# A change to a kernel

A Trainium2 kernel in raw Bass. Each change is traced through the code before it is run; then its result is given, and at the end why.

## The inputs

From the reference program:

~~~python
D_MODEL = 1024
BATCH = 1
SEQ = 512
DEPTH = 2
A_HEADS = 8
A_HEAD_DIM = 64
A_V_DIM = 2 * A_HEAD_DIM
A_WIDTH = A_HEADS * A_V_DIM
B_HEADS = 8
B_QK_DIM = 64
B_V_DIM = 128
B_WIDTH = B_HEADS * B_V_DIM
CONV_WIDTH = 4
CHUNK = 64
Q_BLOCK = 128
ROPE_THETA = 10000.0
EPS = 1e-6
NEG_INIT = -1e30
SPLITS = (
    A_HEADS * 2 * A_HEAD_DIM,
    A_HEADS * 2 * A_HEAD_DIM,
    A_WIDTH,
    A_WIDTH,
    2 * B_HEADS * B_QK_DIM,
    B_WIDTH,
    B_HEADS,
    B_HEADS,
    B_WIDTH,
    B_WIDTH,
    D_MODEL,
    D_MODEL,
)
D_IN = sum(SPLITS)
RET_HEADS = 4
RET_QK_DIM = 128
RET_V_DIM = 256
RET_CHUNK = 128
SB_HEADS = 8
SB_HEAD_DIM = 128
SB_BLOCK = 128
D_FF = 4 * D_MODEL
ROPE_BASE = 10000.0
NORM_EPS = 1e-6
GN_EPS = 1e-5
RET_QK = RET_HEADS * RET_QK_DIM
RET_V = RET_HEADS * RET_V_DIM
SB_W = SB_HEADS * SB_HEAD_DIM
IN_SIZES = (RET_QK, RET_QK, RET_V, RET_V, SB_W, SB_W, SB_W, D_MODEL, D_MODEL)
D_IN_2 = RET_QK * 2 + RET_V * 2 + SB_W * 3 + D_MODEL * 2
def setup_inputs(seed=0):
    out = dict(first_inputs(seed))
    for name, value in second_inputs(seed + 1).items():
        if name != "x":
            out[name + "_2"] = value
    return out
def setup_inputs(seed=0):
    import zlib
    import numpy as np
    out = dict(_drawn_inputs(seed))
    spreads = {}
    factors = {'q_norm_g': 6.205,
     'k_norm_g': 5.398,
     'attn_norm_g': 3.233,
     'conv_b': 5.672,
     'igate_b': 64.0,
     'mlstm_norm_g': 7.953,
     'g_mix_2': 2.984,
     'g_final_2': 7.397,
     'g_mlp_2': 3.921}
    for name, (base, spread) in spreads.items():
        noise = np.random.default_rng([zlib.crc32(name.encode()), seed]).standard_normal(out[name].shape)
        drawn = base * np.exp(spread * noise) if base else spread * noise
        out[name] = __import__('jax').numpy.asarray(drawn.astype(out[name].dtype))
    for name, factor in factors.items():
        out[name] = (out[name] * factor).astype(out[name].dtype)
    return out
~~~

## The kernel

This version passes the check below. Parts that the changes do not touch are left out, as marked.

~~~python
import math
from contextlib import ExitStack, contextmanager
import numpy as np
import concourse.bass as bass
from concourse import mybir
F32 = mybir.dt.float32
F32R = mybir.dt.float32r
BF16 = mybir.dt.bfloat16
I32 = mybir.dt.int32
ACT = mybir.ActivationFunctionType
ALU = mybir.AluOpType
AX_X = mybir.AxisListType.X
P = 128
D = 1024
S = 512
DEPTH = 2
KT = D // P
TB = S // P
# ... lines 19 to 22 left out
B_HEADS, B_DK, B_DV = 8, 64, 128
AQ, AK, AV, AZ, BQK, BV, BO, BZ, GA1, GB1 = (KT * i for i in range(10))
GATES = 6 * D
R_HEADS, R_DK, R_DV = 4, 128, 256
# ... lines 27 to 29 left out
SOFF = [0, 512, 1024, 896]
# ... lines 31 to 34 left out
RING = 4
# ... lines 36 to 101 left out
    def at(self, name, more=0, div=1, times=1):
        v = (self.n.get(name, 0) + more) // div * times
        for reg, per in self.terms:
            k = per.get(name, 0)
            assert k % div == 0, (name, k, div)
            if k:
                v = reg * (k // div * times) + v
        return v
# ... lines 110 to 142 left out
class Memory:
    def __init__(self, nc, ctx):
# ... lines 145 to 257 left out
        self.va0 = place.put("va0", [P, TB, B_DV + 4])
        self.va1 = place.put("va1", [P, TB, B_DV + 4])
        self.e0 = place.put("e0", [P, TRI])
        self.hs = place.put("hs", [P, TB, B_DV])
        self.h_sq = place.put("h_sq", [P, TB, B_DV])
# ... lines 263 to 278 left out
        self.rvT0 = place.put("rvT0", [P, S])
        self.rvT1 = place.put("rvT1", [P, S])
        self.rv_hi = place.put("rv_hi", [P, TB, R_DV], F32R)
        self.dec = place.put("dec", [P, S])
        self.rg0 = place.put("rg0", [P, S])
        self.rg1 = place.put("rg1", [P, S])
        self.stq_lo = place.put("stq_lo", [P, S], F32R)
        self.sv_lo = place.put("sv_lo", [P, TB, S_DH], F32R)
        self.rv_lo = place.put("rv_lo", [P, TB, R_DV], F32R)
        self.sw_hi = place.put("sw_hi", [P, TRI], F32R)
        low = place.cursor
        self.sw_lo = place.put("sw_lo", [P, TRI], F32R)
        place = Region(nc, low, o_rest)
        self.rq_cos = place.put("rq_cos", [P, S])
        self.rk_cos = place.put("rk_cos", [P, S])
        place = Region(nc, o_u + 4 * S * 4, o_rest)
        self.ro = place.put("ro", [P, TB, R_DV])
        place = Region(nc, o_u + 8 * S * 4, o_rest)
        self.left = place.put("left", [P, TRI])
        place = Region(nc, o_a, o_w)
        self.up_hi = place.put("up_hi", [P, 16, S], F32R)
        self.up_lo = place.put("up_lo", [P, 16, S], F32R)
        place = Region(nc, o_u, o_rest)
        self.m0 = place.put("m0", [P, S])
        self.m1 = place.put("m1", [P, S])
        self.mm0 = place.put("mm0", [P, S])
        self.mm1 = place.put("mm1", [P, S])
        place = Region(nc, o_u, o_rest)
        self.yq_lo = place.put("yq_lo", [P, S], F32R)
        self.yk_lo = place.put("yk_lo", [P, S], F32R)
        self.yq_hi = place.put("yq_hi", [P, S], F32R)
        self.yk_hi = place.put("yk_hi", [P, S], F32R)
        place = Region(nc, o_u + 4 * S * 4, o_rest)
        self.rq_lo = place.put("rq_lo", [P, S], F32R)
        self.rk_lo = place.put("rk_lo", [P, S], F32R)
        self.rq_hi = place.put("rq_hi", [P, S], F32R)
        self.rk_hi = place.put("rk_hi", [P, S], F32R)
        self.va, self.e = [self.va0, self.va1], [self.e0, self.e1]
        self.rvT, self.rg = [self.rvT0, self.rvT1], [self.rg0, self.rg1]
        self.m, self.mm = [self.m0, self.m1], [self.mm0, self.mm1]
        self.bank = [ctx.enter_context(nc.psum_tensor(f"bank{i}", [P, 512], F32)) for i in range(8)]
SEMAPHORES = """
raw_in0 raw_in1 raw_in2 raw_in3 acc_free0 acc_free1 split out_ready out_done used w_step pv_done h_ready
misc_free xn_ready xT_done sq_ready ss_done vT_ready vT_done qk_ready scores_done rows_begun score1_done a_ready p_ready turned
v_ready aT_ready on_ready oT_done wif_ready gates_done rows_ready erow_ready pe_step rowsT_done row_in
hs_ready row_out bqk_ready bs_done bvT_ready bvT_done bw_ready bv_ready bpv_done bon_ready boT_done sk_ready
z_done svT_ready svT_done om_ready w_ready wT_done sw_hi_ready sw_ready sv_ready so_free so_done rvT_ready rvT_done rqk_ready
rs_done rw_ready rv_ready rpv_done ro_ready roT_done branch_a branch_b u_ready col_in ident_in masks_ready up_ready
act_step x_done gain_in rms_ready h_hi_ready prm_in rstd_ready max_ready o_rstd_ready f_in row_ln_ready
rows_m_ready bsig_ready pcol_ready e_ready b_rstd_ready gate_ready og_ready sA_ready sB_ready mask_in
pos_in angles_ready sin_ready lam_sum lam_exp rot_q_in rot_k_in sig_ready yq_ready yk_ready zg_ready table_in
# ... lines 330 to 336 stand in the diff
    with ctx:
        m = Memory(nc, ctx)
        rows = nc.dram_tensor("rows", (B_HEADS // 2, 2 * S), F32, kind="Internal").ap()
        s = {name: ctx.enter_context(nc.semaphore(name)) for name in SEMAPHORES}
        x_in = [s[f"x_in{b}"] for b in range(TB)]
        raw_in = [s[f"raw_in{i}"] for i in range(RING)]
        acc_free = [s["acc_free0"], s["acc_free1"]]
        acc = [m.bank[0], m.bank[1]]
# ... lines 345 to 351 stand in the diff
        order = (3, 2, 1, 0)
        halves = ((3, 2), (1, 0))
        turn = [m.bank[2][:, 0:512], m.bank[4][:, 0:384], m.bank[6][:, 0:384]]
        pairs = ((1, 3), (3, 2), (2, 1), (0, 0))
        pv = m.bank[3]
        xb = [m.bank[2 + i] for i in range(TB)]
        turned = [[m.bank[6], m.bank[2]], [misc, m.bank[3]], [m.bank[6], m.bank[4]], [m.bank[3], m.bank[2]]]
        angles_turned, rows_turned = m.bank[5], m.bank[2]
        x_rows = t["x"].rearrange("b (t p) d -> p (b t) d", p=P)
        block = ctx.enter_context(nc.Block())
        @block.sync
        def _(sp):
            at = Place(sp)
            def panel(w, l, n):
                slot = at.slot(RING)
                sp.wait_ge(s["used"], at.at("panel", 1))
                sp.dma_start(m.raw[:, slot], t[w][bass.ds(l, 1), bass.ds(n, 1)].squeeze(0).squeeze(0)
                             ).then_inc(raw_in[slot], 16)
                at.add("panel")
            def merge(l, gates, ga, gb, wa, wb):
                with at.loop(KT, panel=4) as n:
                    panel(gates, l, n + ga)
                    panel(gates, l, n + gb)
                    panel(wa, l, n)
                    panel(wb, l, n)
            def project(l, w):
                with at.loop(2, panel=4) as c:
                    for q in range(KT // 2):
                        panel(w, l, c * (KT // 2) + q)
            for b in range(2):
                sp.dma_start(m.x[:, b], x_rows[:, b]).then_inc(x_in[b], 16)
            with at.loop(DEPTH, panel=PANELS_L1) as l:
                panel("w_in", l, AQ)
                panel("w_in", l, AK)
                panel("w_in", l, AV)
                with at.loop(A_HEADS - 1, panel=4) as i:
                    panel("w_in", l, i + (AQ + 1))
                    panel("w_in", l, i + (AK + 1))
                    panel("w_in", l, i + (AV + 1))
                    panel("w_in", l, i + AZ)
                panel("w_in", l, AZ + A_HEADS - 1)
                with at.loop(B_HEADS // 2, panel=8) as j:
                    panel("w_in", l, j + BQK)
                    panel("w_in", l, j + (BQK + B_HEADS // 2))
                    panel("w_in", l, j * 2 + BV)
                    panel("w_in", l, j * 2 + (BV + 1))
                    for a in range(2):
                        panel("w_in", l, j * 2 + (BO + a))
                        panel("w_in", l, j * 2 + (BZ + a))
                merge(l, "w_in", GA1, GB1, "w_out_a", "w_out_b")
                project(l, "w_o")
# ... lines 403 to 433 left out
        def _(pool):
            at = Place(pool)
            def split_panel():
# ... lines 437 to 439 left out
                for half in range(2):
                    w = slice(half * 512, half * 512 + 512)
# ... lines 442 to 451 left out
        def _(pe):
# ... lines 453 to 455 left out
            def product(dst, hi, lo, rhs_hi, rhs_lo, first, last, **more):
                nc.tensor.matmul(dst, hi, rhs_lo, start=first, stop=False, **more)
                nc.tensor.matmul(dst, lo, rhs_hi, start=False, stop=False, **more)
                return nc.tensor.matmul(dst, hi, rhs_hi, start=False, stop=last, **more)
            def gemm(x_hi, x_lo):
# ... lines 461 to 464 left out
                for k in range(KT):
                    if k == KT // 2:
                        pe.wait_ge(s["split"], at.at("panel", times=2) + 2)
                    w = slice(k * P, k * P + P)
                    mm = product(acc[c][:], m.w_hi[:, slot, w], m.w_lo[:, slot, w], x_hi[:, k], x_lo[:, k],
# ... lines 470 to 473 left out
            def first_panels():
                slots = [(at.n.get("panel", 0) + i) % RING for i in range(2)]
                banks = [acc[(at.n.get("acc", 0) + i) % 2] for i in range(2)]
                def half(i, tok):
                    for k in range(KT):
                        w = slice(k * P, k * P + P)
                        mm = product(banks[i][:, tok], m.w_hi[:, slots[i], w], m.w_lo[:, slots[i], w],
                                     m.h_hi[:, k, tok], m.h_lo[:, k, tok], k == 0, k == KT - 1)
                    return mm
                early, late = slice(0, 2 * P), slice(2 * P, S)
# ... lines 484 to 498 left out
            def project(x_hi, x_lo, tiles, ready, before, last):
                count = tiles // 2
                held = HELD if last else 1
                def part(q, b):
                    slot, tok = (at.n.get("panel", 0) + q) % RING, slice(b * P, b * P + P)
                    for k in range(2):
                        w = slice(k * 512, k * 512 + 512)
                        kt = 2 * q + k
                        mm = product(xb[b][:], x_hi[:, kt, tok], x_lo[:, kt, tok], m.w_hi[:, slot, w],
                                     m.w_lo[:, slot, w], kt == 0, kt == tiles - 1)
                    return mm
                for q in range(count - held):
                    pe.wait_ge(s["split"], at.at("panel", q + 1, times=2))
                    pe.wait_ge(s[ready], before + (2 * q + 2))
                    for b in range(TB):
                        if q == 0:
                            pe.wait_ge(s["x_done"], at.at("xb", times=TB) + (TB + b + 1))
                        mm = part(q, b)
                    mm.then_inc(s["used"], 1)
                for b in range(TB):
                    for q in range(count - held, count):
# ... lines 520 to 522 left out
                        mm = part(q, b)
# ... lines 524 to 534 left out
            def turn_block(b):
# ... lines 536 to 538 left out
                elif b > 1:
# ... lines 540 to 563 left out
            def scores():
                pe.wait_ge(s["qk_ready"], at.at("a", 1, times=2))
                pe.wait_ge(s["on_ready"], at.at("a", 1))
                for both in pairs:
                    if both[1] == 1:
                        pe.wait_ge(s["score1_done"], at.at("a", 1))
                    for part in range(3):
                        for k, qb in enumerate(both):
                            r = slice(64 * k, 64 * k + 64)
                            tok, keys = slice(qb * P, qb * P + P), slice(0, (qb + 1) * P)
                            q = m.q_lo if part == 1 else m.q_hi
                            key = m.k_lo if part == 0 else m.k_hi
                            mm = nc.tensor.matmul(sq[k][qb], q[r, tok], key[r, keys], start=part == 0, stop=part == 2)
                            if part == 2 and both == pairs[0] and k == 0:
                                mm.then_inc(s["score1_done"], 1)
                            elif part == 2 and both in pairs[1:] and (k, qb) in ((0, 3), (1, 1), (1, 0)):
                                mm.then_inc(s["scores_done"], 1)
            def weight_turns(g):
                pe.wait_ge(s["a_ready"], at.at("a", times=TB) + (1, 2, 4)[g])
                start = QOFF[groups[g][0]]
                for qb in groups[g]:
                    for sb in range(qb + 1):
                        o = QOFF[qb] + sb * P
                        mm = nc.tensor.transpose(turn[g][:, o - start:o - start + P], m.p0[:, o:o + P], m.ident[:])
                mm.then_inc(s["turned"], 1)
            def values(g):
                if g == 0:
                    pe.wait_ge(s["v_ready"], at.at("a", 1))
                    pe.wait_ge(s["max_ready"], at.at("a", times=TB) + TB)
                pe.wait_ge(s["aT_ready"], at.at("a", times=len(groups)) + (g + 1))
                for qb in groups[g]:
                    for sb in range(qb + 1):
                        o = QOFF[qb] + sb * P
                        mm = nc.tensor.matmul(pv[:, qb * P:qb * P + P], m.p1[:, o:o + P], m.v[:, sb],
                                              start=sb == 0, stop=sb == qb)
                if g == len(groups) - 1:
                    mm.then_inc(s["pv_done"], 1)
            def output_turns():
                pe.wait_ge(s["on_ready"], at.at("a", 2))
                misc_bank()
                turn4(misc, lambda b: m.o_sb[:, b]).then_inc(s["oT_done"], 1)
            def h_gemm():
                gemm(m.h_hi, m.h_lo)
            def gate_rows():
                pe.wait_ge(s["wif_ready"], at.at("layer", 1))
                misc_bank()
                for k in range(KT):
                    mm = product(misc[0:16, :], m.wif_hi[:, k], m.wif_lo[:, k], m.h_hi[:, k], m.h_lo[:, k],
                                 k == 0, k == KT - 1)
                mm.then_inc(s["gates_done"], 1)
            def row_turns():
                pe.wait_ge(s["rows_ready"], at.at("layer", 1))
                pe.wait_ge(s["erow_ready"], at.at("layer", 1))
                pe.sem_inc(s["pe_step"], 1)
                for i, row in enumerate((m.grow, m.floor)):
                    for b in range(TB):
# ... lines 620 to 647 stand in the diff
                pe.wait_ge(s["bon_ready"], at.at("pair", times=2) + (a + 1))
                misc_bank()
                turn4(misc, lambda b: m.hs[:, b]).then_inc(s["boT_done"], 1)
            def z_scores(a):
                pe.wait_ge(s["sk_lo_ready"], at.at("r", times=2) + (a + 1))
                if a == 0:
                    pe.wait_ge(s["rw_ready"], at.at("r", times=3) + 4)
                for qb in ZORDER:
                    tok, n = slice(qb * P, qb * P + P), (qb + 1) * P
                    more = dict(skip_group_check=True)
                    nc.tensor.matmul(zt[qb], m.stq_hi[:, tok], m.stk_lo[:, 0:n], start=True, stop=False, **more)
                    nc.tensor.matmul(zt[qb][:, qb * P:n], m.ident_b[:], m.mx_b[:], start=False, stop=False, **more)
                    nc.tensor.matmul(zt[qb], m.stq_lo[:, tok], m.stk_hi[:, 0:n], start=False, stop=False, **more)
                    mm = nc.tensor.matmul(zt[qb], m.stq_hi[:, tok], m.stk_hi[:, 0:n], start=False, stop=True, **more)
                    if qb != 2:
                        mm.then_inc(s["z_done"], 1)
            def s_value_turns(a):
                pe.wait_ge(s["svT_ready"], at.at("r", times=2) + (a + 1))
                misc_bank()
                turn4(misc, lambda b: m.svT[:, b * P:b * P + P]).then_inc(s["svT_done"], 1)
            def stick_turns(a):
                pe.wait_ge(s["w_ready"], at.at("r", times=2) + (a + 1))
                for sb in (0, 1, 3, 2):
                    for qb in range(sb, TB):
                        o = ZOFF[qb] + sb * P
                        mm = nc.tensor.transpose(st[sb][:, (qb - sb) * P:(qb - sb) * P + P], m.om[:, o:o + P],
                                                 m.ident[:])
                    if sb != 1:
                        mm.then_inc(s["wT_done"], 1)
            def s_values(a):
                pe.wait_ge(s["sw_ready"], at.at("r", times=2) + (a + 1))
                pe.wait_ge(s["sv_ready"], at.at("r", times=2) + (a + 1))
                pe.wait_ge(s["so_free"], at.at("r", times=2) + (a + 1))
                for sb in range(TB):
                    n = S - sb * P
                    w = slice(SOFF[sb], SOFF[sb] + n)
                    mm = product(m.bank[5][:, sb * P:S], m.sv_hi[:, sb], m.sv_lo[:, sb], m.sw_hi[:, w],
                                 m.sw_lo[:, w], sb == 0, sb == TB - 1)
                mm.then_inc(s["so_done"], 1)
            def r_value_turns(half):
                pe.wait_ge(s["rvT_ready"], at.at("r", times=2) + (half + 1))
                misc_bank()
                turn4(misc, lambda b: m.rvT[half][:, b * P:b * P + P]).then_inc(s["rvT_done"], 1)
            def r_scores():
                pe.wait_ge(s["rqk_ready"], at.at("r", 1, times=2))
                pe.wait_ge(s["bank2_free"], at.at("r", 1))
                for sb in reversed(range(TB)):
                    keys, tok = slice(sb * P, sb * P + P), slice(sb * P, S)
                    mm = product(st[sb], m.rk_hi[:, keys], m.rk_lo[:, keys], m.rq_hi[:, tok], m.rq_lo[:, tok],
                                 True, True)
                mm.then_inc(s["rs_done"], 1)
            def r_values():
                pe.wait_ge(s["rv_ready"], at.at("r", 1, times=2))
                for qb in range(TB):
# ... lines 702 to 704 left out
                    for sb in range(qb + 1):
                        w = SOFF[sb] + (qb - sb) * P
                        mm = product(m.bank[5 + qb // 2][:, o:o + R_DV], m.sw_hi[:, w:w + P], m.sw_lo[:, w:w + P],
                                     m.rv_hi[:, sb], m.rv_lo[:, sb], sb == 0, sb == qb)
                mm.then_inc(s["rpv_done"], 1)
            def r_output_turns(half):
# ... lines 711 to 713 left out
                turn4((misc, m.bank[2])[half], lambda b: m.ro[:, b, half * P:half * P + P]).then_inc(s["roT_done"], 1)
# ... lines 715 to 718 left out
                    pe.wait_ge(s["branch_a"], at.at("merge", 1, times=KT))
                    gemm(m.a_hi, m.a_lo)
                    pe.wait_ge(s["branch_b"], at.at("merge", 1, times=KT))
                    gemm(m.b_hi, m.b_lo)
                at.add("merge")
            def project_merged():
                for c in range(2):
                    project(m.u_hi, m.u_lo, KT, "u_ready", at.at("merge", -1, times=KT) + 1, c == 1)
            pe.wait_ge(s["ident_in"], 16)
            pe.wait_ge(s["angles_ready"], 1)
            turn4(angles_turned, lambda b: m.angles[:, b].rearrange("p r f -> p (r f)")).then_inc(s["angT_done"], 1)
            turn_block(0)
            turn_block(1)
            pe.sem_inc(s["used"], RING - 2)
            with at.loop(DEPTH, panel=PANELS_L1, acc=PANELS_L1 - PANELS_D, xb=2, norm=1, layer=1, merge=1,
                         a=A_HEADS, pair=B_HEADS // 2, misc=PE_MISC_L1):
                first_panels()
                pe.wait_ge(s["masks_ready"], 5)
                group_sum(0, 0)
                h_gemm()
                group_sum(1, 0)
                value_turns(0)
                gate_rows()
                with at.loop(A_HEADS - 1, panel=4, acc=4, a=1, misc=4):
                    scores()
                    h_gemm()
                    h_gemm()
                    group_sum(0, 1)
                    for g in range(len(groups)):
                        weight_turns(g)
                    h_gemm()
                    group_sum(1, 1)
                    for g in range(len(groups)):
                        values(g)
                    value_turns(1)
                    h_gemm()
                    output_turns()
                    at.add("a")
                scores()
                h_gemm()
                h_gemm()
                h_gemm()
                for g in range(len(groups)):
                    weight_turns(g)
                h_gemm()
                for g in range(len(groups)):
                    values(g)
                h_gemm()
                output_turns()
                row_turns()
                at.add("a")
                at.add("layer")
# ... lines 771 to 781 stand in the diff
                    h_gemm()
                    m_output_turns(1)
                    at.add("pair")
                with at.loop(B_HEADS // 2 - 1, panel=8, acc=8, pair=1, misc=4):
                    pair_of_heads()
                    for _ in range(4):
                        h_gemm()
                pair_of_heads()
                merge()
                project_merged()
            with at.loop(DEPTH, panel=PANELS_L2, acc=PANELS_L2 - PANELS_D - 2 * PANELS_DOWN, xb=6, norm=2,
                         merge=1, r=R_HEADS, half=2, misc=PE_MISC_L2):
                def attention_turn(first):
                    if first:
                        first_panels()
                    else:
                        h_gemm()
                        h_gemm()
                    h_gemm()
                    h_gemm()
                    r_value_turns(0)
                    h_gemm()
                    r_value_turns(1)
                    r_scores()
                    h_gemm()
                    r_values()
                    z_scores(0)
                    h_gemm()
                    h_gemm()
                    s_value_turns(0)
                    stick_turns(0)
                    h_gemm()
                    s_values(0)
                    z_scores(1)
                    h_gemm()
                    h_gemm()
                    s_value_turns(1)
                    stick_turns(1)
                    h_gemm()
                    s_values(1)
                    r_output_turns(0)
                    r_output_turns(1)
                    at.add("r")
                attention_turn(True)
                with at.loop(R_HEADS - 1, panel=12, acc=12, r=1, misc=5):
                    attention_turn(False)
                merge()
                project_merged()
                for f in range(2):
                    if f == 0:
                        first_panels()
# ... lines 833 to 843 left out
        def _(act):
            at = Place(act)
            activation = nc.scalar.activation
            def own(ins):
                ins.then_inc(s["act_step"], at.add("own"))
# ... lines 849 to 940 left out
            def qk_out(which, dst, sq_buf):
# ... lines 942 to 944 left out
                act.sem_inc(s["qk_copied"], 1)
# ... lines 946 to 962 left out
            def exponentials():
                for j, qb in enumerate(order):
                    act.wait_ge(s["max_ready"], at.at("a", times=TB) + (j + 1))
                    w = slice(QOFF[qb], QOFF[qb] + (qb + 1) * P)
                    for k, p in enumerate((m.p0, m.p1)):
                        i = 2 * qb + k
                        ins = activation(p[:, w], p[:, w], ACT.Exp, bias=m.sm[:, 20 + i:21 + i], scale=-1.0,
                                         accum_out=m.sm[:, 28 + i:29 + i])
                    ins.then_inc(s["p_ready"], 1)
# ... lines 972 to 975 left out
            def head_rstd():
                act.wait_ge(s["pv_done"], at.at("a", 2))
                for b in range(TB):
                    ins = activation(m.o_sq[:, b], pv[:, b * P:b * P + P], ACT.Square,
                                     scale=m.sm[:, 36 + 2 * b:37 + 2 * b], accum_out=m.sm[:, 48 + b:49 + b])
                own(ins)
                inv_sqrt(m.sm[:, 52:56], m.sm[:, 48:52], 1.0 / A_DV, m.col[:, 2:3], s["o_rstd_ready"])
            def sigmoid_out(dst, ready, free):
                c = panel_done()
                ins = activation(dst[:], acc[c][:], ACT.Sigmoid)
                if free:
                    own(ins)
                    act.sem_inc(acc_free[c], 1)
                    act.sem_inc(ready, 1)
                else:
                    ins.then_inc(ready, 1)
# ... lines 992 to 1006 left out
            def m_sigmoid(src, dst, ready_src):
                act.wait_ge(ready_src, at.at("pair", 1))
                activation(dst[:], src[:], ACT.Sigmoid).then_inc(s["bsig_ready"], 1)
            def m_decays(a):
                act.wait_ge(s["diag_ready"], at.at("pair", times=2) + (a + 1))
                act.wait_ge(s["pcol_ready"], at.at("pair", 1))
                for sb in range(TB):
                    bias, o = m.pcol[:, a, sb:sb + 1], SOFF[sb]
                    ins = activation(m.e[a][:, o:o + P], m.row_diag[:, a, sb * P:sb * P + P], ACT.Exp, bias=bias)
                    if sb < TB - 1:
                        ins = activation(m.e[a][:, o + P:o + S - sb * P], m.row[:, a, (sb + 1) * P:S], ACT.Exp,
                                         bias=bias)
                ins.then_inc(s["e_ready"], 1)
            def m_values_out(a):
                act.wait_ge(s["bvT_done"], at.at("pair", times=2) + (a + 1))
                own(activation(m.va[a][:, :, 0:B_DV], misc[:].rearrange("p (b e) -> p b e", e=P), ACT.Copy))
                act.sem_inc(s["misc_free"], 1)
                act.sem_inc(s["bv_ready"], 1)
            def m_rstd(a):
                act.wait_ge(s["hs_ready"], at.at("pair", times=2) + (a + 2))
                for b in range(TB):
                    ins = activation(m.h_sq[:, b], m.hs[:, b], ACT.Square, accum_out=m.sm[:, 68 + b:69 + b])
                own(ins)
                inv_sqrt(m.sm[:, 72:76], m.sm[:, 68:72], 1.0 / B_DV, m.col[:, 2:3], s["b_rstd_ready"])
            def m_o_gate(a):
                act.wait_ge(s["gate_ready"], at.at("pair", times=2) + (a + 1))
                sigmoid_out(m.og, s["og_ready"], free=True)
            def stick_kept(a):
                for i, (o, n) in enumerate(ST_BANKS):
                    act.wait_ge(s["z_done"], at.at("r", times=6) + (3 * a + i + 1))
                    activation(m.om[:, o:o + n], m.bank[2 + i][:, 0:n], ACT.Sigmoid,
                               scale=-1.0).then_inc(s["om_ready"], 1)
            def stick_weights_high(a):
                for i, (o, n) in enumerate(ST_BANKS):
                    act.wait_ge(s["wT_done"], at.at("r", times=6) + (3 * a + i + 1))
                    activation(m.sw_hi[:, o:o + n], m.bank[2 + i][:, 0:n], ACT.Copy).then_inc(s["sw_hi_ready"], 1)
# ... lines 1043 to 1045 left out
            def r_weights_high():
                for i, (o, n) in enumerate(ST_BANKS):
                    act.wait_ge(s["rom_ready"], at.at("r", times=3) + (i + 1))
                    activation(m.sw_hi[:, o:o + n], m.om[:, o:o + n], ACT.Copy).then_inc(s["rw_hi_ready"], 1)
            def r_qk_out(dst):
                c = panel_done()
                own(activation(dst[:], acc[c][:], ACT.Copy))
                act.sem_inc(s["rqk_copied"], 1)
# ... lines 1054 to 1081 left out
            with at.loop(DEPTH, panel=PANELS_L1, acc=PANELS_L1 - PANELS_D, norm=1, proj=1, layer=1, a=A_HEADS,
                         pair=B_HEADS // 2, u=KT, own=ACT_L1) as l:
# ... lines 1084 to 1130 left out
                def pair_of_heads():
# ... lines 1132 to 1141 left out
                    at.add("pair")
# ... lines 1143 to 1145 left out
                with at.loop(B_HEADS // 2 - 1, panel=8, acc=8, pair=1, own=ACT_B) as j:
# ... lines 1147 to 1220 left out
        def _(dve):
            at = Place(dve)
            tt, ts, stt = nc.vector.tensor_tensor, nc.vector.tensor_scalar, nc.vector.scalar_tensor_tensor
            for name, credit in (("misc_free", 1), ("on_ready", 1), ("hs_ready", 1),
# ... lines 1225 to 1227 left out
            def own(ins):
                ins.then_inc(s["dve_step"], at.add("own"))
# ... lines 1230 to 1247 left out
            def h_low(b):
                for j in range(2):
                    dve.wait_ge(s["h_hi_ready"], at.at("norm", times=KT) + (2 * b + j + 1))
                    tiles, tok = slice(j * TB, j * TB + TB), slice(b * P, b * P + P)
                    ins = tt(m.h_lo[:, tiles, tok], turned[b][j][:].rearrange("p (k t) -> p k t", t=P),
                             m.h_hi[:, tiles, tok].bitcast(F32), ALU.subtract)
                    if turned[b][j] is misc:
                        own(ins)
                        dve.sem_inc(s["misc_free"], 1)
                        dve.sem_inc(s["h_ready"], 1)
                    else:
                        ins.then_inc(s["h_ready"], 1)
# ... lines 1260 to 1311 left out
            def cosines(which, ahead):
                dve.wait_ge(s["qk_copied"], at.at("a", ahead, times=2) + (which + 1))
# ... lines 1314 to 1327 left out
            def maxima(i, ahead):
# ... lines 1329 to 1332 left out
                for k, p in enumerate((m.p0, m.p1)):
                    ins = nc.vector.tensor_tensor_reduce(
                        p[:, QOFF[qb]:QOFF[qb] + (qb + 1) * P], sq[k][qb], m.mq_row[:, (TB - 1 - qb) * P:],
                        op0=ALU.add, op1=ALU.min, scale=m.sm[:, 84 + 2 * qb + k:85 + 2 * qb + k], scalar=-BIG_NEG,
                        accum_out=m.sm[:, 20 + 2 * qb + k:21 + 2 * qb + k])
                ins.then_inc(s["max_ready"], 1)
            def combine(half):
                dve.wait_ge(s["p_ready"], at.at("a", times=TB) + 2 * (half + 1))
                lo = halves[half][1]
                sums, inverse = m.sm[:, 28 + 2 * lo:32 + 2 * lo], m.sm[:, 36 + 2 * lo:40 + 2 * lo]
                own(nc.vector.reciprocal(inverse, sums))
                own(stt(m.sm[:, 44 + lo:46 + lo], sums.rearrange("p (b k) -> p b k", k=2)[:, :, 0],
                        m.prm[:, NEG_LAMBDA:NEG_LAMBDA + 1], inverse.rearrange("p (b k) -> p b k", k=2)[:, :, 1],
                        ALU.mult, ALU.mult))
                for qb in halves[half]:
                    w = slice(QOFF[qb], QOFF[qb] + (qb + 1) * P)
                    stt(m.p0[:, w], m.p1[:, w], m.sm[:, 44 + qb:45 + qb], m.p0[:, w], ALU.mult,
                        ALU.add).then_inc(s["a_ready"], 1)
            def masked(ahead):
                dve.wait_ge(s["pv_done"], at.at("a", ahead + 1))
                dve.wait_ge(s["rstd_ready"], at.at("a", ahead, times=2) + 1)
                for i in range(TB):
                    maxima(i, ahead)
            def weights():
                for half in range(2):
                    combine(half)
            def head_normalised():
                dve.wait_ge(s["o_rstd_ready"], at.at("a", 1))
                own(tt(m.sm[:, 56:60].unsqueeze(2), m.sm[:, 52:56].unsqueeze(2),
                       m.sm[:, 36:44].rearrange("p (b k) -> p b k", k=2)[:, :, 0:1], ALU.mult))
                tt(m.o_sb[:], pv[:].rearrange("p (b e) -> p b e", e=P),
                   m.sm[:, 56:60].unsqueeze(2).to_broadcast([P, TB, P]), ALU.mult).then_inc(s["on_ready"], 1)
            def head_gate():
                dve.wait_ge(s["sig_ready"], at.at("a", 1))
                c = take_panel()
                own(tt(m.sz[:], acc[c][:], m.sg[:], ALU.mult))
                dve.sem_inc(acc_free[c], 1)
            def head_gated():
                dve.wait_ge(s["oT_done"], at.at("a", 1))
                own(stt(m.sz[:], misc[:], m.prm[:, G_A_SCALED:G_A_SCALED + 1], m.sz[:], ALU.mult, ALU.mult))
                dve.sem_inc(s["misc_free"], 1)
            def head_branch(k):
                head_gated()
                split(tile(m.a_hi, k), tile(m.a_lo, k), m.sz[:], s["branch_a"])
            def convolve(y, kt, ready):
                c = panel_done()
                a = acc[c]
                w = [m.prm[:, bass.ds(kt + (CONV_W + KT * tap), 1)] for tap in range(A_TAPS)]
                own(ts(y[:], a[:], w[A_TAPS - 1], m.prm[:, bass.ds(kt + CONV_B, 1)], ALU.mult, ALU.add))
                for tap in range(A_TAPS - 2, -1, -1):
                    d = A_TAPS - 1 - tap
                    own(stt(y[:, d:], a[:, :S - d], w[tap], y[:, d:], ALU.mult, ALU.add))
                dve.sem_inc(acc_free[c], 1)
                dve.sem_inc(ready, 1)
            def m_weights(a):
                dve.wait_ge(s["e_ready"], at.at("pair", times=2) + (a + 1))
# ... lines 1389 to 1399 stand in the diff
                own(ins)
                own(stt(mag, den, -1.0, den, ALU.mult, ALU.max))
                own(tt(mag, mag, m.ecol[:, bass.ds(j * 2 + a, 1)].squeeze(1), ALU.max))
                own(nc.vector.reciprocal(den, mag))
                for k in range(2):
                    ins = tt(m.hs[:, 2 * k:2 * k + 2], outs[k][:, :, 0:B_DV],
                             den[:, 2 * k:2 * k + 2].unsqueeze(2).to_broadcast([P, 2, B_DV]), ALU.mult)
                ins.then_inc(s["hs_ready"], 1)
            def m_normalised(a):
                dve.wait_ge(s["b_rstd_ready"], at.at("pair", times=2) + (a + 1))
                tt(m.hs[:], m.hs[:], m.sm[:, 72:76].unsqueeze(2).to_broadcast([P, TB, B_DV]),
                   ALU.mult).then_inc(s["bon_ready"], 1)
            def m_gate(a):
                dve.wait_ge(s["zg_ready"], at.at("pair", times=2) + (a + 1))
                take_panel()
                c = take_panel()
                own(tt(m.gate[:], acc[c][:], m.zg[:], ALU.mult))
                dve.sem_inc(acc_free[c], 1)
                dve.wait_ge(s["og_ready"], at.at("pair", times=2) + (a + 1))
                own(tt(m.gate[:], m.gate[:], m.og[:], ALU.mult))
                dve.sem_inc(s["gate_ready"], 1)
            def m_branch(j, a):
                dve.wait_ge(s["boT_done"], at.at("pair", times=2) + (a + 1))
                own(stt(m.gate[:], misc[:], m.prm[:, G_B:G_B + 1], m.gate[:], ALU.mult, ALU.mult))
                dve.sem_inc(s["misc_free"], 1)
                split(tile(m.b_hi, j * 2 + a), tile(m.b_lo, j * 2 + a), m.gate[:], s["branch_b"])
            def merge():
                with at.loop(KT, panel=4, acc=4, u=1, own=4) as n:
                    dve.wait_ge(s["sA_ready"], at.at("u", 1))
                    take_panel()
                    take_panel()
                    c = panel_done()
                    own(tt(m.sig_a[:], acc[c][:], m.sig_a[:], ALU.mult))
                    dve.sem_inc(acc_free[c], 1)
                    dve.wait_ge(s["sB_ready"], at.at("u", 1))
                    c = panel_done()
                    own(tt(m.sig_b[:], acc[c][:], m.sig_b[:], ALU.mult))
                    dve.sem_inc(acc_free[c], 1)
                    own(tt(m.sig_a[:], m.sig_a[:], m.sig_b[:], ALU.add))
                    split(tile(m.u_hi, n), tile(m.u_lo, n), m.sig_a[:], s["u_ready"])
                    at.add("u")
            def stick_query_low(a):
                dve.wait_ge(s["stq_ready"], at.at("r", times=2) + (a + 1))
                c = take_panel()
                own(stt(m.stq_lo[:], acc[c][:], S_DH ** -0.5, m.stq_hi[:].bitcast(F32), ALU.mult, ALU.subtract))
                dve.sem_inc(acc_free[c], 1)
            def stick_key_low(a):
                dve.wait_ge(s["sk_ready"], at.at("r", times=2) + (a + 1))
                c = take_panel()
                own(stt(m.stk_lo[:], acc[c][:], 1.0, m.stk_hi[:].bitcast(F32), ALU.mult, ALU.subtract))
                dve.sem_inc(acc_free[c], 1)
# ... lines 1451 to 1479 left out
            def stick_weights_low(a):
                for i, (o, n) in enumerate(ST_BANKS):
                    dve.wait_ge(s["sw_hi_ready"], at.at("r", times=6) + (3 * a + i + 1))
                    ins = tt(m.sw_lo[:, o:o + n], m.bank[2 + i][:, 0:n], m.sw_hi[:, o:o + n].bitcast(F32),
                             ALU.subtract)
                ins.then_inc(s["sw_ready"], 1)
            def r_values_low(half):
                dve.wait_ge(s["rv_hi_ready"], at.at("r", times=2) + (half + 1))
                w = slice(half * P, half * P + P)
# ... lines 1489 to 1492 left out
            def stick_branch(i, a):
                dve.wait_ge(s["so_done"], at.at("r", times=2) + (a + 1))
                hi, lo = tile(m.b_hi, i * 2 + a), tile(m.b_lo, i * 2 + a)
                own(ts(hi, m.bank[5][:], 1.0, None, ALU.mult))
                own(tt(lo, m.bank[5][:], hi.bitcast(F32), ALU.subtract))
                dve.sem_inc(s["so_free"], 1)
                dve.sem_inc(s["branch_b"], 1)
            def r_cosines(which, dst):
                dve.wait_ge(s["rqk_copied"], at.at("r", times=2) + (which + 1))
# ... lines 1502 to 1507 left out
            def r_weights():
                dve.wait_ge(s["rs_done"], at.at("r", 1))
                dve.wait_ge(s["dec_in"], at.at("r", 1, times=16))
                for sb in (0, 1, 3, 2):
                    n = S - sb * P
                    ins = tt(m.om[:, SOFF[sb]:SOFF[sb] + n], st[sb], m.dec[:, 0:n], ALU.mult)
                    if sb != 1:
                        ins.then_inc(s["rom_ready"], 1)
            def r_weights_low():
                for i, (o, n) in enumerate(ST_BANKS):
                    dve.wait_ge(s["rw_hi_ready"], at.at("r", times=3) + (i + 1))
                    tt(m.sw_lo[:, o:o + n], m.om[:, o:o + n], m.sw_hi[:, o:o + n].bitcast(F32),
                       ALU.subtract).then_inc(s["rw_ready"], 1)
            def r_statistics():
                dve.wait_ge(s["rpv_done"], at.at("r", 1))
                for b in range(TB):
                    ins = nc.vector.bn_stats(m.sm[:, 12 + 6 * b:18 + 6 * b],
                                             m.bank[5 + b // 2][:, (b % 2) * R_DV:(b % 2) * R_DV + R_DV])
                own(ins)
                dve.sem_inc(s["stats_step"], 1)
                for b in range(TB):
                    ins = nc.vector.bn_aggr(m.sm[:, 56 + 2 * b:58 + 2 * b], m.sm[:, 12 + 6 * b:18 + 6 * b])
                ins.then_inc(s["var_ready"], 1)
            def r_normalised():
                dve.wait_ge(s["r_rstd_ready"], at.at("r", 1))
                for b in range(TB):
                    ins = ts(m.ro[:, b], m.bank[5 + b // 2][:, (b % 2) * R_DV:(b % 2) * R_DV + R_DV],
                             m.sm[:, 56 + 2 * b:57 + 2 * b], m.sm[:, 64 + b:65 + b], ALU.subtract, ALU.mult)
                ins.then_inc(s["ro_ready"], 1)
# ... lines 1537 to 1541 left out
            def r_branch(i, half):
                dve.wait_ge(s["roT_done"], at.at("r", times=2) + (half + 1))
                own(tt(m.rg[half][:], (misc, m.bank[2])[half][:], m.rg[half][:], ALU.mult))
# ... lines 1545 to 1549 left out
            for b in range(TB):
                ins = ts(m.ang[:, b * 32:b * 32 + 32], m.col[:, 8:40], m.posf[:, b:b + 1], None, ALU.mult)
            own(ins)
# ... lines 1553 to 1585 left out
            with at.loop(DEPTH, panel=PANELS_L1, acc=PANELS_L1 - PANELS_D, norm=1, proj4=2, layer=1, a=A_HEADS,
                         pair=B_HEADS // 2, u=KT, own=DVE_L1):
# ... lines 1588 to 1613 left out
                for va in m.va:
                    nc.vector.memset(va[:, :, B_DV:B_DV + 1], 1.0)
# ... lines 1616 to 1620 left out
                def columns_of_pair(j):
                    ts(m.pcol[:], m.gcol[:, bass.ds(j * 2, 2)], 1.0, None, ALU.mult).then_inc(s["pcol_ready"], 1)
                def diagonals():
                    dve.wait_ge(s["row_in"], at.at("pair", 1, times=16))
                    for a in range(2):
                        tt(m.row_diag[:, a], m.row[:, a], m.ms_b[:], ALU.add).then_inc(s["diag_ready"], 1)
                def queries_and_keys():
                    take_panel()
                    take_panel()
                    dve.wait_ge(s["bsig_ready"], at.at("pair", times=2) + 1)
                    own(stt(m.yq[:], m.yq[:], B_DK ** -0.5, m.sgq[:], ALU.mult, ALU.mult))
                    dve.wait_ge(s["bsig_ready"], at.at("pair", times=2) + 2)
                    own(tt(m.yk[:], m.yk[:], m.sgk[:], ALU.mult))
                    split(m.yq_hi[:], m.yq_lo[:], m.yq[:], s["bqk_ready"])
                    split(m.yk_hi[:], m.yk_lo[:], m.yk[:], s["bqk_ready"])
                def pair_of_heads(j):
# ... lines 1637 to 1646 left out
                    at.add("pair")
# ... lines 1648 to 1655 left out
                with at.loop(B_HEADS // 2 - 1, panel=8, acc=8, pair=1, own=DVE_B) as j:
# ... lines 1657 to 1717 left out
def lay_out(inputs):
# ... lines 1719 to 1733 left out
    gates = slice(GATES, GATES + 2 * B_HEADS)
# ... lines 1735 to 1760 left out
~~~

## The check

Each version is built for the chip and then run in the instruction-level simulator with its race detector on. The run must end, and the outputs must be finite and agree with the reference within bounds. A version can fail by a data race, a semaphore race, a deadlock, NaN or inf, wrong values, a read of memory that it has not written, or a refusal by the build. The simulator fills memory that was never written with NaN and refuses most reads of bytes that still belong to an earlier tile.

## Change 1, to the kernel above

~~~diff
--- before.py
+++ after.py
@@ -330,7 +330,7 @@
 dec_in rotq2_in rotk2_in rsig_ready var_ready r_rstd_ready up_sq_ready gfin_in dve_step stats_step x_in0 x_in1
 x_in2 x_in3 xb_done bank2_free diag_ready stq_ready sk_lo_ready sv_hi_ready
 rv_hi_ready angT_done
-rom_ready rw_hi_ready qk_copied rqk_copied
+score2_done rom_ready rw_hi_ready qk_copied rqk_copied
 """.split()
 def program(nc, t, out):
     ctx = ExitStack()
@@ -345,7 +345,10 @@
         misc = m.bank[7]
         st = [m.bank[2][:, 0:512], m.bank[3][:, 0:384], m.bank[4][:, 0:256], m.bank[3][:, 384:512]]
         zt = [m.bank[3][:, 384:512], m.bank[4][:, 0:256], m.bank[3][:, 0:384], m.bank[2][:, 0:512]]
-        mst = [m.bank[4][:, 0:512], m.bank[5][:, 0:384], m.bank[6][:, 0:256], m.bank[5][:, 384:512]]
+        mst = [[m.bank[4 - 2 * a][:, 0:512], m.bank[5 - 2 * a][:, 0:384], m.bank[6][:, 256 * a:256 * a + 256],
+                m.bank[5 - 2 * a][:, 384:512]] for a in range(2)]
+        mpairs = ((2, 0), (0, 1), (1, 3), (3, 2))
+        mpv = [[m.bank[4 - 2 * a + k][:, 0:2 * (B_DV + 4)] for k in range(2)] for a in range(2)]
         sq = [[m.bank[4 + k][:, 384:512], m.bank[6][:, 256 * k:256 * k + 256], m.bank[4 + k][:, 0:384],
                m.bank[2 + k][:, 0:512]] for k in range(2)]
         groups = ((3,), (2,), (0, 1))
@@ -620,28 +623,36 @@
                         mm = nc.tensor.transpose(rows_turned[:, (i * TB + b) * 8:(i * TB + b) * 8 + 8],
                                                  row[:, b * P:b * P + P], m.ident[0:8, 0:8])
                 mm.then_inc(s["rowsT_done"], 1)
-            def m_scores(a):
-                if a == 0:
-                    pe.wait_ge(s["bqk_ready"], at.at("pair", 1, times=2))
-                r = slice(64 * a, 64 * a + 64)
-                for sb in range(TB):
-                    keys, tok = slice(sb * P, sb * P + P), slice(sb * P, S)
-                    mm = product(mst[sb], m.yk_hi[r, keys], m.yk_lo[r, keys], m.yq_hi[r, tok], m.yq_lo[r, tok],
-                                 True, True)
-                mm.then_inc(s["bs_done"], 1)
+            def m_scores():
+                pe.wait_ge(s["bqk_ready"], at.at("pair", 1, times=2))
+                pe.wait_ge(s["pcol_ready"], at.at("pair", 1))
+                pe.wait_ge(s["hs_ready"], at.at("pair", times=2) + 1)
+                for both in mpairs:
+                    if both == mpairs[-1]:
+                        pe.wait_ge(s["score2_done"], at.at("pair", 1))
+                    for part in range(3):
+                        for a, sb in enumerate(both):
+                            r = slice(64 * a, 64 * a + 64)
+                            keys, tok = slice(sb * P, sb * P + P), slice(sb * P, S)
+                            key = m.yk_lo if part == 1 else m.yk_hi
+                            q = m.yq_lo if part == 0 else m.yq_hi
+                            mm = nc.tensor.matmul(mst[a][sb], key[r, keys], q[r, tok], start=part == 0, stop=part == 2)
+                            if part == 2 and both == mpairs[0] and a == 0:
+                                mm.then_inc(s["score2_done"], 1)
+                            elif part == 2 and both == mpairs[-1]:
+                                mm.then_inc(s["bs_done"], 1)
             def m_value_turns(a):
                 pe.wait_ge(s["bvT_ready"], at.at("pair", times=2) + (a + 1))
                 misc_bank()
                 turn4(misc, lambda b: m.vTb[:, b * P:b * P + P]).then_inc(s["bvT_done"], 1)
             def m_values(a):
-                pe.wait_ge(s["hs_ready"], at.at("pair", times=2) + (a + 1))
                 pe.wait_ge(s["bw_ready"], at.at("pair", times=2) + (a + 1))
                 pe.wait_ge(s["bv_ready"], at.at("pair", times=2) + (a + 1))
                 for qb in range(TB):
                     o = (qb % 2) * (B_DV + 4)
                     for sb in range(qb + 1):
                         w = SOFF[sb] + (qb - sb) * P
-                        mm = nc.tensor.matmul(m.bank[2 + qb // 2][:, o:o + B_DV + 1], m.e[a][:, w:w + P],
+                        mm = nc.tensor.matmul(mpv[a][qb // 2][:, o:o + B_DV + 1], m.e[a][:, w:w + P],
                                               m.va[a][:, sb, 0:B_DV + 1], start=sb == 0, stop=sb == qb)
                 mm.then_inc(s["bpv_done"], 1)
             def m_output_turns(a):
@@ -771,11 +782,10 @@
                 def pair_of_heads():
                     h_gemm()
                     m_value_turns(0)
-                    m_scores(0)
+                    m_scores()
                     m_value_turns(1)
                     h_gemm()
                     m_values(0)
-                    m_scores(1)
                     h_gemm()
                     m_output_turns(0)
                     m_values(1)
@@ -1389,11 +1399,11 @@
                 dve.wait_ge(s["bs_done"], at.at("pair", times=2) + (a + 1))
                 for sb in range(TB):
                     w = slice(SOFF[sb], SOFF[sb] + S - sb * P)
-                    ins = tt(m.e[a][:, w], mst[sb], m.e[a][:, w], ALU.mult)
+                    ins = tt(m.e[a][:, w], mst[a][sb], m.e[a][:, w], ALU.mult)
                 ins.then_inc(s["bw_ready"], 1)
             def m_output(j, a):
                 dve.wait_ge(s["bpv_done"], at.at("pair", times=2) + (a + 1))
-                outs = [m.bank[2 + k][:, 0:2 * (B_DV + 4)].rearrange("p (b e) -> p b e", e=B_DV + 4) for k in range(2)]
+                outs = [mpv[a][k].rearrange("p (b e) -> p b e", e=B_DV + 4) for k in range(2)]
                 den, mag = m.sm[:, 56:60], m.sm[:, 60:64]
                 for k in range(2):
                     ins = nc.vector.tensor_copy(den[:, 2 * k:2 * k + 2], outs[k][:, :, B_DV])
~~~

### Trace

1. Inventory.
- Semaphore list: adds `score2_done`.
- Bank views: `mst` becomes per head. Head 0 has bank4[0:512], bank5[0:384], bank6[0:256], bank5[384:512]. Head 1 has bank2[0:512], bank3[0:384], bank6[256:512], bank3[384:512]. New `mpairs`, and `mpv`: banks 4,5 for head 0, banks 2,3 for head 1.
- `m_scores`: both heads in one call, interleaved; waits on `bqk_ready`, `pcol_ready`, `hs_ready`, `score2_done`; two `bs_done` increments.
- `m_values`: loses its `hs_ready` wait and writes `mpv[a]`.
- `pair_of_heads` (PE): one `m_scores()`; `m_scores(1)` removed.
- DVE: `m_weights` reads `mst[a][sb]`; `m_output` reads `mpv[a]`.

2. Coverage and arithmetic. `mpairs` gives head 0 the blocks 2,0,1,3 and head 1 the blocks 0,1,3,2, so each of the four is made once. The old `product` did hi·rhs_lo, lo·rhs_hi, hi·hi. Part 0 is `yk_hi`,`yq_lo`; part 1 is `yk_lo`,`yq_hi`; part 2 is hi,hi. The products and their order are the same. Output widths are 512, 384, 256 and 128, equal to `S - sb * P`, and all fit their views. PE writes F32 PSUM and DVE reads one PSUM input beside an SBUF `m.e[a]`, which is legal.

3. Can two row tiles meet in a bank? Head 0 uses rows 0-63, head 1 rows 64-127.
- Pair (2,0): bank 6 low and bank 2.
- Pair (0,1): bank 4 and bank 3.
- Pair (1,3): bank 5 and bank 3.
- Pair (3,2): bank 5 and bank 6 high.
Banks 3 and 5 are each reused by the same row tile. Bank 6 passes from head 0 to head 1, and the Trainium skill's PSUM page forbids simultaneous writes from different row tiles to one bank. Before the last pair stands `pe.wait_ge(s["score2_done"], at.at("pair", 1))`. The increment is on head 0's third matmul of the first pair: one per call, value p+1 at pair p (1, then 4 at the last pair of layer 0, 8 at the end). The handover is ordered.

4. Do start flags spoil an open group? `start` clears bits across the bank. Bank 3's block 1 closes in pair 1 before block 3 starts; bank 5's block 1 closes in pair 2 before block 3; bank 6 low closes in pair 0. Interleaved groups inside a pair are always in different banks. Clearing bits leaves data in place, so finished blocks survive for DVE.

5. `bs_done` counts. In the last pair, head 0's part 2 increments first and head 1's second: 2 per call. `m_weights(a)` waits for 2p+a+1: 1 and 2 at p=0, 7 and 8 at p=3. Matmuls complete in program order, as the tensor page states, so 2p+1 means every head 0 block is complete.

6. What remains in flight at 2p+1? One matmul: head 1, block 2, part 2, into bank6[256:512]. DVE `m_weights(0)` then reads `mst[0][0]` (bank 4), `mst[0][1]` (bank 5) and third `mst[0][2]`, bank6[0:256]. Do these race? The bytes are disjoint. By bank, no semaphore orders the last matmul against that third read, so the bank rule is kept only by time. The remaining matmul follows directly with no wait and streams 256 columns. DVE must first pass 512 + 384 columns reading PSUM, at 0.96 GHz over 930 ns, before it reaches bank 6. Even at a quarter of the warm rate 256 columns take about 430 ns. Actual overlap is not expected, though this is an ordering by duration.

7. Is that pattern already in the passing code? In `scores`, `scores_done` rises at (1,1), when bank4[0:384] is complete, while the next pair writes bank4[384:512]. Whether `maxima` reads bank 4 on that count lies in lines left out (1329 to 1332), so this gives a hint only. Step 6 stays as the principal risk.

8. Overwriting earlier contents at pair p. `hs_ready` has credit 1 in the DVE preamble, and `m_output` adds one per head, so 2p+1 is reached after `m_output` of pair p-1, head 1. That instruction is the last DVE read of banks 2,3. Head 0's output read of banks 4,5 and the `m_weights(1)` read of bank 6 come earlier on DVE. At p=0 the value 1 is the credit alone, so other guards must serve there.

9. Pair 0 on its own. Bank 3 held `pv`, read by `head_normalised`; `output_turns` waits on `on_ready` before `m_scores`. Its earlier Square read on ACT precedes `o_rstd_ready`, which DVE awaits. Banks 2, 4 and 6 held weight turns, whose readers finished before `aT_ready` let `values` run. Bank 2 then held `rows_turned`. The new `pcol_ready` wait covers the copy into `m.gcol`, since `columns_of_pair` reads `gcol`. The copy that yields `ecol` is in lines left out, so its place relative to `pcol_ready` is not visible.

10. Values. `m_values(0)` overwrites banks 4,5 after `bw_ready` 2p+1, raised by the fourth DVE read of head 0's scores. PE's own score writes there came earlier in order. `m_values(1)` overwrites banks 2,3 after 2p+2. `m_output(0)` reads only banks 4,5. Bank 6 is not a value bank. Groups of two in a bank run one after another on PE.

11. What did the removed `hs_ready` wait guard? For a=1 it kept `m_output(0)` reads of banks 2,3 ahead of new values; the banks now differ. Does `m.hs` lose a guard? `m_output(1)` writes it after `bpv_done` 2p+2, raised by a matmul issued after `m_output_turns(0)`, and PE completes those in order. The turns themselves waited for `bon_ready`, so ACT's Square and DVE's scaling are past. For a=0 the wait now stands in `m_scores`.

12. Deadlock. `bqk_ready` needs only q/k panels already issued. `hs_ready` 2p+1 was already implied by the previous `m_output_turns(1)`, which awaited `bon_ready`. `pcol_ready` p+1 comes from a DVE instruction with no wait of its own; its position is unprinted, but ACT's `m_decays` needs it before `e_ready`, hence before `m_weights(0)`. PE then needs no other new event. `score2_done` is met by PE's own earlier matmul.

13. `yq_*` and `yk_*` now have their last read earlier than before, so their next rewrite is no less protected. After the last pair, `project` writes banks 2-5 behind `u_ready`, which DVE raises after the last `m_output`.

14. Weighing. Counts, addresses, groups and credits agree. The riskiest new access is DVE's read of bank6[0:256] after the first `bs_done`; disjoint bytes and two long reads before it keep it clear, though by bank it is unordered. The unseen `ecol` copy is second. The forecast is a pass, with a bank conflict as the likeliest alternative.

Verdict before the run: it passes the check (chance of passing: 70 in 100).

### Result

The version failed with a data race.

~~~text
PsumBankConflict: PSUM bank conflict (core 0): DVE READ(bank6) and the earlier PE WRITE(bank6) both use PSUM bank 6, partitions 0-31, and nothing orders them: the earlier instruction is PE instruction #1488 and engine DVE is only synchronized with PE instructions through #1487.
Prior Instruction I-2075 :  PE Matmult out=[dt.float32@bank6_set+256:[[512, 128], [1, 256]]] in=[dt.float32r@yq_hi_173_set+33024:[[512, 64], [1, 256]], dt.float32r@yk_hi_174_set+33024:[[512, 64], [1, 128]]] start_tensor_calc=False stop_tensor_calc=True tile_size=(64, 128) tile_position=(64, 0)  update:S[bs_done]++1
Current Instruction I-8429 : DVE TensorTensor out=[dt.float32@e0_133_set+1024:[[1280, 128], [1, 256]]] in=[dt.float32@bank6_set:[[512, 128], [1, 256]], dt.float32@e0_133_set+1024:[[1280, 128], [1, 256]]] op=AluOpType.mult 
~~~

## Trying a fix

Step 6 found this fault: PE #1488 is head 1's block 2 matmul into bank6[256:512], and I-8429 is `m_weights(0)` reading bank6[0:256] after the first `bs_done`. Duration is no order. Both heads' weights must wait for the pair's second `bs_done`.

~~~diff
--- before.py
+++ after.py
@@ -1397,5 +1397,5 @@
             def m_weights(a):
                 dve.wait_ge(s["e_ready"], at.at("pair", times=2) + (a + 1))
-                dve.wait_ge(s["bs_done"], at.at("pair", times=2) + (a + 1))
+                dve.wait_ge(s["bs_done"], at.at("pair", 1, times=2))
                 for sb in range(TB):
                     w = slice(SOFF[sb], SOFF[sb] + S - sb * P)
~~~

At pair p both waits become 2p+2, the increment on the very matmul that the message names, so every score write precedes every DVE read of `mst`. PE needs no DVE event between its two increments, so no cycle arises and the counts stay. The interleaving is untouched. The unseen `ecol` copy out of bank 2 and later bank reuse remain as risks, but the score writes to bank 2 raised no conflict before the reported one. Chance of passing: 91 in 100.

The patched version passed the check.

The run confirms the ordering in the simulator; the patched version was not run on a chip. The patch cures the fault. "Both heads' weights must wait" is too broad: head 1 already waited for 2p+2, and of head 0's reads only the one in bank 6 needs it. Given up is the overlap of head 0's bank 4 and 5 reads with that matmul; a wait before the `sb == 2` read would keep it. The `ecol` remark rests on left-out lines.

## Why change 1 failed

The deciding rule stands in the Trainium skill's PSUM page: accesses are guarded by bank × quadrant, not by address, and a TensorE write with a VectorE read at disjoint columns raised `PSUM_COLLISION`.

Before the change, `m_scores(1)` came after `m_values(0)`, whose `bw_ready` wait covered all of head 0's score reads.

A chip is harmed if the two accesses overlap in time. The two long DVE reads that come first make that unlikely; not run.

The trace in hindsight. Step 6 wrote "by bank, no semaphore orders the last matmul against that third read", then closed it with "Actual overlap is not expected, though this is an ordering by duration". The assumption was that elapsed time counts as order, while the check includes a race detector. The increment `elif part == 2 and both == mpairs[-1]` beside the wait `+ (a + 1)` showed the gap before the run.

Step 7 offered `scores_done` as a possible precedent and, rightly, as a hint only. The wait in `maxima` is unprinted, so it supported nothing.

Step 14 ranked a certain missing edge below a pass. Step 4's "finished blocks survive" is right about data but does not bear on access order. The second risk named, the unseen `ecol` copy in step 9, is untouched by the repair, and the patched version passes with it as it stands.

To carry over. When tiles with separate completion counts share a PSUM bank, check each pair of accesses by two different engines to one quadrant of that bank, disjoint columns included. One must be ordered before the other: for a read and the other tile's write, for instance, the reader's count covers that write, or that write waits for the read. A gap that only instruction durations close is a race under this check.
